# Modulated transformer layer: feed-forward, attention plus windowed pooling, feed-forward

A Trainium2 kernel in raw Bass, and a series of changes to it. Each change is traced through the code, then its result is given.

The kernel runs one layer over 1024 tokens: a gated feed-forward, a mixer with sink attention and windowed pooling, and a second gated feed-forward, with conditioning vectors scaling inputs and gates. Each engine has its own instruction stream, and the feed-forward streams loop over 11 units of two 128-column weight blocks. Weights and activations are split into a high and a low part, and the Tensor engine adds three partial products into the eight banks of `ps`. The Scalar engine makes the high parts and activations, and the Vector engine makes the low parts, residuals, normalisation and softmax steps. Many buffers are reused at fixed addresses, and counted semaphores carry the order between engines and between dependent ops of one engine.

## The inputs

The reference program's inputs, by name, type and shape:

~~~text
x: float32 [1, 1024, 1024]
c: float32 [1, 1024]
w_ada: float32 [1, 1024, 9216]
b_ada: float32 [1, 9216]
ffn1_w1: float32 [1, 1024, 2816]
ffn1_w3: float32 [1, 1024, 2816]
ffn1_w2: float32 [1, 2816, 1024]
ln1_g: float32 [1, 1024]
ln1_b: float32 [1, 1024]
w_in: float32 [1, 1024, 1280]
b_in: float32 [1, 1280]
attn_sinks: float32 [1, 8]
w_pool: float32 [1, 4, 128, 128]
pool_scale: float32 [1, 512]
w_out: float32 [1, 1024, 1024]
b_out: float32 [1, 1024]
ln2_g: float32 [1, 1024]
ln2_b: float32 [1, 1024]
ffn2_w1: float32 [1, 1024, 2816]
ffn2_w3: float32 [1, 1024, 2816]
ffn2_w2: float32 [1, 2816, 1024]
ln3_g: float32 [1, 1024]
ln3_b: float32 [1, 1024]
~~~

## The kernel

This version passes the check below. Parts that the changes do not touch are left out, as marked.

~~~python
import concourse.bass as bass
from concourse import mybir
from contextlib import ExitStack
P = 128
D = 1024
S = 1024
H = 512
KC = D // P
FF = 2816
ITER = FF // (2 * P)
HEAD = 64
NH = 8
WIN = (2, 4, 8, 16)
PAD = 16
ALPHA = 2.0 ** 0.25
EPS = 1e-5
NVEC = 9
IN_W = 1280
IN_PAIRS = 5
OUT_PAIRS = 4
PAIR0 = (0, 2 * ITER + 2 * IN_PAIRS + 2 * OUT_PAIRS)
MIX0 = 2 * ITER
ADA_EARLY = 2
ADA_UNITS = NVEC - ADA_EARLY
V_BADA, V_LN, V_BOUT, V_BIN, V_PS = 0, 72, 120, 128, 138
NV = 142
C_A, C_B, C_AG, C_AB, C_GATE, C_N = 0, 8, 16, 24, 32, 40
Q, K, V, PL = "q", "k", "v", "p"
Z_ORDER = ([(K, 0), (V, 0), (Q, 0), (Q, 1), (Q, 2), (Q, 3), (PL, 0), (PL, 1), (PL, 2), (PL, 3)],
           [(K, 0), (V, 0), (PL, 0), (PL, 1), (PL, 2), (PL, 3), (Q, 0), (Q, 1), (Q, 2), (Q, 3)])
Z_COL = {Q: 0, K: 4, V: 5, PL: 6}
Z_DMAS = {Q: 2, K: 1, V: 1, PL: 1}
NZ = 10
OUT0 = 2 * NZ
OUT_DMAS = 3
def pair_dmas(n):
    if n < MIX0 or n >= PAIR0[1]:
        return 2
    m = 2 * (n - MIX0)
    if m < OUT0:
        return sum(Z_DMAS[Z_ORDER[m // NZ][m % NZ + j][0]] for j in range(2))
    return 2 * OUT_DMAS
def raw_count(n):
    return 16 * sum(pair_dmas(x) for x in range(n % 2, n + 1, 2))
def above(eng, sem, n):
    if not isinstance(n, int) or n > 0:
        eng.wait_ge(sem, n)
def layer(nc, t, o_out):
    f32, f32r, u32 = mybir.dt.float32, mybir.dt.float32r, mybir.dt.uint32
    ALU, ACT, AX = mybir.AluOpType, mybir.ActivationFunctionType, mybir.AxisListType
    cur = [(nc.sbuf_base + 31) // 32 * 32]
    def at(name, shape, dtype, offset=None):
        size = 4
        for x in shape[1:]:
            size *= x
        if offset is None:
            offset = cur[0]
            cur[0] += (size + 31) // 32 * 32
        return nc.alloc_sbuf_tensor_at(name, shape, dtype, offset=offset)
    u_at = cur[0]
    u_hi = at("u_hi", [P, KC, S], f32r)
    u_lo = at("u_lo", [P, KC, S], f32r)
    acc = at("acc", [P, KC, S], f32)
    w_raw = [at(f"w_raw{s}", [P, 2, KC, P], f32) for s in range(2)]
    w_hi = [at(f"w_hi{s}", [P, 2, KC, P], f32r) for s in range(2)]
    w_lo = [at(f"w_lo{s}", [P, 2, KC, P], f32r) for s in range(2)]
    hid = at("hid", [P, 4, PAD + H], f32)
    scratch = at("scratch", [P, 3, D], f32)
    ident = at("ident", [P, P], f32)
    ones = at("ones", [P, P], f32)
    mean_w = at("mean_w", [P, P], f32)
    vec = at("vec", [P, NV], f32)
    mods = at("mods", [P, NVEC * KC], f32)
    coef = at("coef", [P, 4 * C_N], f32)
# ... lines 75 to 89 left out
    x_nat = at("x_nat", [P, S // P, D], f32, over)
    ada_sb = [at(f"ada{v}", [P, KC, D], f32, u_at + v * KC * S * 4) for v in range(ADA_EARLY)]
    x_u32 = at("x_u32", [P, 2, H], f32, over + 4096)
    vec_rows = [at(f"vec_rows{r}", [P, P], f32, cur[0] - 8192 + 512 * r) for r in range(2)]
# ... lines 94 to 102 left out
    pt = at("pt", [P, 2, 4, P], f32)
    pool_in = at("pool_in", [P, 4, PAD + H], f32)
    w_pool = at("w_pool", [P, 4, P], f32)
    own_mask = at("own_mask", [P, P], f32)
    own_t = at("own_t", [P, 2, P], f32)
    inv_cnt = at("inv_cnt", [P, 4, PAD], f32)
    assert cur[0] <= nc.sbuf_usable_end, (cur[0], nc.sbuf_usable_end)
    ctx = ExitStack()
    with ctx:
        ps = ctx.enter_context(nc.psum_tensor("ps", [P, 8, H], f32))
        def sem(name):
            return ctx.enter_context(nc.semaphore(name))
# ... lines 115 to 118 left out
        const_ok, small_ok = sem("const_ok"), sem("small_ok")
        vec_t, vec_ok, cact_ok = sem("vec_t"), sem("vec_ok"), sem("cact_ok")
        mod0_ps, mod_ok, coef_ok = sem("mod0_ps"), sem("mod_ok"), sem("coef_ok")
        x_tr = sem("x_tr")
# ... lines 123 to 133 left out
        sink_in, tab_in, rope_in, mask_ok, sink_ok = sem("sink_in"), sem("tab_in"), sem("rope_in"), sem("mask_ok"), sem("sink_ok")
        shuf_ok, rope_s, rope_c, rope_ok = sem("shuf_ok"), sem("rope_s"), sem("rope_c"), sem("rope_ok")
        v_t, v_ok = sem("v_t"), sem("v_ok")
        pad_ok, win_ok, diff_ok, carry_ok = sem("pad_ok"), sem("win_ok"), sem("diff_ok"), sem("carry_ok")
        pool_done, ph_ok, pl_ok = sem("pool_done"), sem("ph_ok"), sem("pl_ok")
        sc_done, prev_ok, sel_ok, max_ok, neg_ok, sd_ok = (sem(n) for n in ("sc_done", "prev_ok", "sel_ok", "max_ok", "neg_ok", "sd_ok"))
# ... lines 140 to 143 left out
        def tok(h):
            return slice(h * H, (h + 1) * H)
        def new_input(st, c):
            if st == 0:
                return acc[:, c, tok(1)]
            return x_u32[:, c % 2] if st == 1 else scratch[:, 1 + c % 2, 0:H]
        w1 = (t["ffn1_w1"], t["ffn2_w1"])
        w3 = (t["ffn1_w3"], t["ffn2_w3"])
        w2 = (t["ffn1_w2"], t["ffn2_w2"])
        def load_ffn_pair(sp, f, i, j):
            for a, w in enumerate((w1[f], w3[f])):
                src = w.rearrange("(k p) n -> p k n", p=P)[:, :, bass.ds(i * (2 * P) + j * P, P)]
                sp.dma_start(w_raw[j][:, a], src).then_inc(raw_in[j], 16)
        def load_w2(sp, f, i):
            src = w2[f].rearrange("(m j p) n -> m p j n", p=P, j=2)[bass.ds(i, 1)]
            sp.dma_start(w2_raw[:, :, :], src.rearrange("m p j n -> (m p) j n")).then_inc(w2_in, 16)
        def load_mix_pair(sp, n):
            for j in range(2):
                m = 2 * (n - MIX0) + j
                dst = w_raw[n % 2][:, j]
                if m < OUT0:
                    kind, c = Z_ORDER[m // NZ][m % NZ]
                    src = t["w_in"].rearrange("(k p) n -> p k n", p=P)
                    if kind == Q:
                        for a in range(2):
                            col = (4 * a + c) * HEAD
                            sp.dma_start(dst[:, :, a * HEAD:(a + 1) * HEAD], src[:, :, col:col + HEAD]).then_inc(raw_in[n % 2], 16)
                    else:
                        col = (Z_COL[kind] + c) * P
                        sp.dma_start(dst, src[:, :, col:col + P]).then_inc(raw_in[n % 2], 16)
                else:
                    col = (m - OUT0) % KC * P
                    wo = t["w_out"][:, col:col + P]
# ... lines 177 to 183 left out
        def _(sp):
# ... lines 185 to 193 left out
            load_ffn_pair(sp, 0, 0, 1)
            sp.wait_ge(vec_ok, 1)
            load_w2(sp, 0, 0)
            def prefetch(f, i, last=False):
                n = PAIR0[f] + 2 * i
                for j in range(2):
                    sp.wait_ge(wl_ok, n + 1 + j)
                    if not last:
                        load_ffn_pair(sp, f, i + 1, j)
                    elif f == 0:
                        load_mix_pair(sp, MIX0 + j)
                if not last:
                    sp.wait_ge(w2l_ok, (ITER * f + i + 1) * 2)
                    load_w2(sp, f, i + 1)
            with sp.Fori(0, ITER - 1) as i:
                prefetch(0, i)
            prefetch(0, ITER - 1, last=True)
            for n in range(MIX0 + 2, PAIR0[1]):
                sp.wait_ge(wl_ok, n - 1)
                load_mix_pair(sp, n)
            for j in range(2):
                sp.wait_ge(wl_ok, PAIR0[1] + j - 1)
                load_ffn_pair(sp, 1, 0, j)
            sp.wait_ge(yl_ok, 16)
# ... lines 218 to 229 left out
        def _(pool):
# ... lines 231 to 238 left out
            def ada_tiles(i):
                for k in range(KC):
                    above(pool, ada_acc, i * KC + k - 1)
                    pool.dma_start(scratch[:, k % 2, :], wa[:, k, bass.ds(i * D + ADA_EARLY * D, D)]).then_inc(ada_tile[k % 2], 16)
            pool.wait_ge(x_in0[1], 16)
# ... lines 244 to 246 left out
            def power(s):
                pool.wait_ge(ln_veps, s + 1)
                pool.tensor_tensor(rstd, var_eps, half_pow, ALU.pow).then_inc(ln_rstd, 1)
            def rope_tables(h):
                pool.dma_start(rope[:, 0], t["rope_cos"][:, tok(h)]).then_inc(rope_in, 16)
                pool.dma_start(rope[:, 1], t["rope_sin"][:, tok(h)]).then_inc(rope_in, 16)
# ... lines 253 to 266 left out
            power(1)
            pool.wait_ge(rope_ok, 5)
            rope_tables(1)
            for s in range(2, 6):
                power(s)
        def split_product(pe, out, w_h, w_l, x_h, x_l, start, stop):
            pe.matmul(out, w_h, x_h, start=start, stop=False)
            pe.matmul(out, w_h, x_l, start=False, stop=False)
            return pe.matmul(out, w_l, x_h, start=False, stop=stop)
        @block.tensor
        def _(pe):
# ... lines 278 to 284 left out
            def up(f, i, j, h, stage=None, between=None):
                e = 4 * (ITER * f + i) + 2 * h + j
                pe.wait_ge(wl_ok, PAIR0[f] + 2 * i + j + 1)
                above(pe, g_ok, e - 1)
                chunk_product(ps[:, 2 * j], j, 0, h, stage).then_inc(ab_done, 1)
                if between:
                    between()
                chunk_product(ps[:, 2 * j + 1], j, 1, h).then_inc(ab_done, 1)
# ... lines 293 to 303 left out
            def ada_reduce(i):
                pe.wait_ge(ada_acc, KC * i + KC)
                for c in range(KC):
                    mm = pe.matmul(ps[:, 6, c:c + 1], scratch[:, 2, c * P:(c + 1) * P], ones[:, 0:1], start=True, stop=True)
                mm.then_inc(ada_red, 1)
            def mean(s):
                pe.wait_ge(ln_sum, s + 1)
                pe.matmul(ps[:, 6], mean_w[:, :], scratch[:, 0, 0:H], start=True, stop=True).then_inc(ln_mean, 1)
            def variance(s):
                pe.wait_ge(sq_used, KC * (s + 1))
                for b in range(4):
                    mm = pe.matmul(ps[:, 7, b:b + 1], scratch[:, 0, H + b * P:H + (b + 1) * P], mean_w[:, 0:1], start=True, stop=True)
                mm.then_inc(ln_var, 1)
            def spread(s):
                pe.wait_ge(ln_diag, s + 1)
                pe.matmul(ps[:, 7], ones[:, :], scratch[:, 1, 0:H], start=True, stop=True).then_inc(ln_bc, 1)
# ... lines 320 to 323 left out
            pe.transpose(ps[:, 2, 0:P], vec_rows[0][:, :], ident[:, :]).then_inc(vec_t, 1)
            pe.transpose(ps[:, 2, P:NV], vec_rows[1][0:NV - P, :], ident[0:NV - P, 0:NV - P]).then_inc(vec_t, 1)
            def x_transpose(r):
                h, c = r // KC, r % KC
# ... lines 328 to 340 left out
            def ffn(f):
                if f == 0:
                    def more_x(r0, r1):
                        pe.wait_ge(x_in1, 16)
                        for r in range(r0, r1):
                            x_transpose(r)
                    up(0, 0, 0, 0, stage=0, between=lambda: more_x(KC, KC + 4))
                    up(0, 0, 1, 0, between=lambda: more_x(KC + 4, KC + 6))
                    more_x(KC + 6, 2 * KC)
                    up(0, 0, 0, 1, stage=1)
                    up(0, 0, 1, 1)
                    ada_reduce(0)
                    down(0, 0, 0)
                else:
                    pe.wait_ge(o_used, 2 * KC)
                    up(1, 0, 0, 0, stage=4)
                    mean(3)
                    up(1, 0, 1, 0, between=lambda: variance(3))
                    spread(3)
                    down(1, 0, 0)
                    up(1, 0, 0, 1, stage=5)
                    up(1, 0, 1, 1)
                def steady(i, ada):
                    up(f, i, 0, 0)
                    up(f, i, 1, 0)
                    down(f, i - 1, 1)
                    up(f, i, 0, 1)
                    up(f, i, 1, 1)
                    down(f, i, 0)
                    if ada:
                        ada_reduce(i)
                if f == 0:
                    with pe.Fori(1, ADA_UNITS) as i:
                        steady(i, True)
                with pe.Fori(ADA_UNITS if f == 0 else 1, ITER - 1) as i:
                    steady(i, False)
                i, s = ITER - 1, 4 * f
                up(f, i, 0, 0)
                up(f, i, 1, 0)
                down(f, i - 1, 1)
                up(f, i, 0, 1)
                down(f, i, 0)
                up(f, i, 1, 1, between=lambda: mean(s))
                down(f, i, 1, 0, 2)
                variance(s)
                down(f, i, 1, 2, 5)
                spread(s)
                down(f, i, 1, 5, KC)
# ... lines 389 to 400 left out
            def v_transposes(h):
                pe.wait_ge(z_used, NZ * h + 2)
                for b in range(4):
                    mm = pe.transpose(ps[:, 4 + 2 * h, b * P:(b + 1) * P], v_tr[:, b * P:(b + 1) * P], ident[:, :])
                mm.then_inc(v_t, 1)
            def scores(n):
                b, kv = n // 2, n % 2
                pe.wait_ge(rope_ok, 5 if n < 8 else 10)
                above(pe, sel_ok, n)
                rows = slice(kv * HEAD, (kv + 1) * HEAD)
# ... lines 411 to 416 left out
            def transposes(n):
                pe.wait_ge(prob_ok, n + 1)
                for c in range(4):
                    mm = pe.transpose(ps[:, 4, c * P:(c + 1) * P], probs[:, c], ident[:, :])
                mm.then_inc(t_done, 1)
# ... lines 422 to 430 left out
            def pool_mix(r):
                pe.wait_ge(diff_ok, r + 1)
                pe.wait_ge(tab_in, 32)
                above(pe, pl_ok, r)
                pe.matmul(ps[:, 7], w_pool[:, r % 4], hid[:, 2 + r % 2, PAD:], start=True, stop=True).then_inc(pool_done, 1)
            project(0, stage=2)
            project(1)
# ... lines 438 to 499 left out
        def _(act):
            def w_split(n, slot, landed, used):
                if used is not None:
                    act.wait_ge(*used)
                act.wait_ge(raw_in[slot], landed)
                act.activation(w_hi[slot][:, :, :, :], w_raw[slot][:, :, :, :], ACT.Copy).then_inc(wh_ok, 1)
            def w2_split(f, i):
                above(act, f_done, 2 * KC * (ITER * f + i))
                act.wait_ge(w2_in, 16 * (ITER * f + i + 1))
                for j in range(2):
                    act.activation(w2_hi[:, j], w2_raw[:, j], ACT.Copy).then_inc(w2h_ok, 1)
            def silu(f, i, j, h):
                e = 4 * (ITER * f + i) + 2 * h + j
                act.wait_ge(ab_done, 2 * e + 1)
                act.activation(hid[:, j, 0:H], ps[:, 2 * j], ACT.Silu).then_inc(silu_ok, 1)
# ... lines 515 to 553 left out
            def ffn(f):
                st, s = 4 * f, 4 * f - 1
                last = ITER - 1
                if f == 0:
                    for c in range(KC):
                        input_hi(0, c)
                    w_split(1, 1, raw_count(1), None)
                    for c in range(KC):
                        input_hi(1, c)
                        if c == 3:
                            silu(0, 0, 0, 0)
                            gate_hi(0, 0, 0, 0)
                    w2_split(0, 0)
                else:
                    silu(1, 0, 0, 0)
                    gate_hi(1, 0, 0, 0)
                    w2_split(1, 0)
                    squares(3)
                silu(f, 0, 1, 0)
                gate_hi(f, 0, 1, 0)
                if f == 1:
                    for c in range(KC):
                        input_hi(5, c)
                def half1(i):
                    for j in range(2):
                        silu(f, i, j, 1)
                        gate_hi(f, i, j, 1)
                        w_split(None, j, raw_count(PAIR0[f] + j) + 32 * (i + 1),
                                (ab_done, 8 * (ITER * f + i) + 6 + 2 * j))
                def steady(i):
                    for j in range(2):
                        silu(f, i, j, 0)
                        gate_hi(f, i, j, 0)
                    w2_split(f, i)
                    half1(i)
                half1(0)
                with act.Fori(1, last) as i:
                    steady(i)
                for j in range(2):
                    silu(f, last, j, 0)
                    gate_hi(f, last, j, 0)
                w2_split(f, last)
                silu(f, last, 0, 1)
                gate_hi(f, last, 0, 1)
                if f == 0:
                    w_split(MIX0, 0, raw_count(MIX0), (ab_done, 8 * last + 6))
                squares(4 * f)
                silu(f, last, 1, 1)
                gate_hi(f, last, 1, 1)
                if f == 0:
                    w_split(MIX0 + 1, 1, raw_count(MIX0 + 1), (ab_done, 8 * last + 8))
            ffn(0)
            def next_pair(m):
                n = MIX0 + m // 2 + 2
                w_split(n, n % 2, raw_count(n), (z_done, m + 1))
            def drain(m):
# ... lines 610 to 618 left out
                elif kind == V:
                    above(act, v_t, h)
                    dst = v_tr[:, :]
                else:
                    if h == 1:
                        act.wait_ge(carry_ok, c + 1)
                    dst = pool_in[:, c, PAD:]
                col = V_BIN + Z_COL[kind] + c
                act.activation(dst, ps[:, m % 2], ACT.Identity, bias=vec[:, col:col + 1]).then_inc(z_used, 1)
            def v_store(h):
                act.wait_ge(v_t, h + 1)
                act.activation(v_sb[:, 4 * h:4 * h + 4], ps[:, 4 + 2 * h].rearrange("p (b n) -> p b n", b=4), ACT.Copy).then_inc(v_ok, 1)
            def banded(block_of):
                return ps[:, 2:4].rearrange("p b (c k) -> p (b c) k", c=2)[:, :, block_of * P:(block_of + 1) * P]
            def before_scores(n):
                act.wait_ge(sc_done, n + 1)
                if n >= 2:
                    act.activation(probs[:, :, :], banded(0), ACT.Copy).then_inc(prev_ok, 1)
# ... lines 637 to 644 left out
            def attn_hi(n):
                b, rows = n // 2, slice(n % 2 * HEAD, (n % 2 + 1) * HEAD)
                act.wait_ge(pv_done, n + 1)
                act.activation(u_hi[rows, 0:4, b * P:(b + 1) * P], ps[rows, 5].rearrange("p (c q) -> p c q", c=4), ACT.Copy).then_inc(yh_ok, 1)
            def pool_hi(r):
                h, g = r // 4, r % 4
                act.wait_ge(pool_done, r + 1)
                act.activation(u_hi[:, 4 + g, tok(h)], ps[:, 7], ACT.Copy, scale=vec[:, V_PS + g:V_PS + g + 1]).then_inc(ph_ok, 1)
            for c in range(KC):
                input_hi(2, c)
# ... lines 655 to 712 left out
        def _(dve):
            f = f32
            def w_low(slot, n):
                dve.wait_ge(wh_ok, n + 1)
                dve.tensor_tensor(w_lo[slot][:, :, :, :], w_raw[slot][:, :, :, :], w_hi[slot][:, :, :, :].bitcast(f),
                                  ALU.subtract).then_inc(wl_ok, 1)
            def w2_low(f_, i):
                for j in range(2):
                    dve.wait_ge(w2h_ok, 2 * (ITER * f_ + i) + j + 1)
                    dve.tensor_tensor(w2_lo[:, j], w2_raw[:, j], w2_hi[:, j].bitcast(f), ALU.subtract).then_inc(w2l_ok, 1)
            def gated(f_, i, j, h):
                e = 4 * (ITER * f_ + i) + 2 * h + j
                dve.wait_ge(silu_ok, e + 1)
                dve.wait_ge(ab_done, 2 * e + 2)
                above(dve, gl_ok, e - 1)
                dve.tensor_tensor(hid[:, 2 + j, 0:H], hid[:, j, 0:H], ps[:, 2 * j + 1], ALU.mult).then_inc(g_ok, 1)
                dve.wait_ge(gh_ok, e + 1)
                dve.tensor_tensor(g_lo[:, h, j], hid[:, 2 + j, 0:H], g_hi[:, h, j].bitcast(f), ALU.subtract).then_inc(gl_ok, 1)
            def residual(f_, i, h, d0=0, d1=KC):
                cf = C_N * (0 if f_ == 0 else 2) + C_GATE
                for d in range(d0, d1):
                    q = 2 * KC * (ITER * f_ + i) + KC * h + d
                    dve.wait_ge(f_done, q + 1)
                    above(dve, f_used, q + 1 - KC)
                    dve.scalar_tensor_tensor(acc[:, d, tok(h)], ps[:, 4 + d % 2], coef[:, cf + d:cf + d + 1], acc[:, d, tok(h)],
                                             ALU.mult, ALU.add).then_inc(f_used, 1)
            def ada_step(i, k):
                dve.wait_ge(ada_tile[k % 2], 16 * (4 * i + k // 2 + 1))
                if k == 0:
                    above(dve, ada_red, i)
                    dve.tensor_scalar(scratch[:, 2], scratch[:, k % 2], c_act[:, k:k + 1], None, ALU.mult).then_inc(ada_acc, 1)
                else:
                    dve.wait_ge(ada_acc, KC * i + k)
                    dve.scalar_tensor_tensor(scratch[:, 2], scratch[:, k % 2], c_act[:, k:k + 1], scratch[:, 2],
                                             ALU.mult, ALU.add).then_inc(ada_acc, 1)
            def ada_store(i):
                dve.wait_ge(ada_red, i + 1)
                cols = bass.ds(i * KC + ADA_EARLY * KC, KC)
                dve.tensor_tensor(mods[:, cols], ps[:, 6, 0:KC], vec[:, cols], ALU.add).then_inc(mod_ok, 1)
            chain = [0]
            def coef_op(what, *args):
                what(*args).then_inc(coef_ok, 1)
                chain[0] += 1
                dve.wait_ge(coef_ok, chain[0])
            def coefs(st):
                cf = C_N * st
                sh, sc, gt = (mods[:, (3 * st + v) * KC:(3 * st + v + 1) * KC] for v in range(3))
                a, b, ag, ab, gate = (coef[:, cf + x:cf + x + KC] for x in (C_A, C_B, C_AG, C_AB, C_GATE))
                g, beta = (vec[:, V_LN + (2 * (st - 1) + v) * KC:V_LN + (2 * (st - 1) + v + 1) * KC] for v in range(2))
                coef_op(dve.tensor_scalar, a, sc, 1.0, None, ALU.add)
                coef_op(dve.tensor_tensor, b, beta, a, ALU.mult)
# ... lines 764 to 768 left out
                if st == 1:
                    bias = vec[:, V_BOUT:V_BOUT + KC]
                    coef_op(dve.tensor_tensor, small[:, 56:64], gate, bias, ALU.mult)
                    coef_op(dve.tensor_tensor, ab, ab, small[:, 56:64], ALU.add)
                else:
                    coef_op(dve.tensor_scalar, gate, gate, 0.5, None, ALU.mult)
            def total(s):
                h = s % 2
                dve.tensor_reduce(scratch[:, 0, 0:H], acc[:, :, tok(h)].rearrange("p c n -> p n c"), AX.X, ALU.add).then_inc(ln_sum, 1)
            def centre(s):
# ... lines 779 to 781 left out
                def add_square(c):
                    dve.wait_ge(ln_sq, KC * s + c + 1)
                    sq = scratch[:, 1 + c % 2, H:]
                    if c == 0:
                        dve.tensor_copy(sq_sum, sq).then_inc(sq_used, 1)
                    else:
                        dve.wait_ge(sq_used, KC * s + c)
                        dve.tensor_tensor(sq_sum, sq_sum, sq, ALU.add).then_inc(sq_used, 1)
                for c in range(KC):
                    dve.tensor_tensor(acc[:, c, tok(h)], acc[:, c, tok(h)], ps[:, 6], ALU.subtract).then_inc(ln_cent, 1)
                    if c >= 2:
                        add_square(c - 2)
                add_square(KC - 2)
                add_square(KC - 1)
            def deviation(s):
                dve.wait_ge(ln_var, s + 1)
                dve.tensor_scalar(var_eps, ps[:, 7, 0:4], EPS, None, ALU.add).then_inc(ln_veps, 1)
            def diagonal(s):
                dve.wait_ge(ln_rstd, s + 1)
                dve.tensor_tensor(scratch[:, 1, 0:H].rearrange("p (b n) -> p b n", b=4),
                                  ident[:, :].unsqueeze(1).broadcast_to([P, 4, P]),
                                  rstd.unsqueeze(2).broadcast_to([P, 4, P]), ALU.mult).then_inc(ln_diag, 1)
            def input_chunks(st, c0=0, c1=KC, tail=True):
                h, cf = st % 2, C_N * (st // 2)
                def low(c):
                    dve.wait_ge(uh_ok, KC * st + c + 1)
                    dve.tensor_tensor(u_lo[:, c, tok(h)], new_input(st, c), u_hi[:, c, tok(h)].bitcast(f),
                                      ALU.subtract).then_inc(ul_ok, 1)
                for c in range(c0, c1):
                    a, b = (coef[:, cf + x + c:cf + x + c + 1] for x in (C_A, C_B))
                    if st < 2:
                        dve.wait_ge(x_tr, KC * st + c + 1)
                        src = ps[:, 4 + (KC * h + c) % 4]
                    else:
                        s = st - 2
                        if c == 0:
                            dve.wait_ge(ln_bc, s + 1)
                        src = acc[:, c, tok(h)]
                        dve.tensor_tensor(src, src, ps[:, 7], ALU.mult).then_inc(ln_t, 1)
                        dve.wait_ge(ln_t, KC * s + c + 1)
                    above(dve, ul_ok, KC * st + c - 1)
                    dve.tensor_scalar(new_input(st, c), src, a, b, ALU.mult, ALU.add).then_inc(u32_ok, 1)
                    if c >= 1:
                        low(c - 1)
                if c1 == KC:
                    low(KC - 1)
            dve.wait_ge(cact_ok, 1)
            for v in (1, 0):
                for k in range(KC):
                    dve.wait_ge(ada_in[v * KC + k], 16)
                    if k == 0:
                        dve.tensor_scalar(acc[:, v], ada_sb[v][:, k], c_act[:, k:k + 1], None, ALU.mult).then_inc(early_acc[v], 1)
                    else:
                        dve.wait_ge(early_acc[v], k)
                        dve.scalar_tensor_tensor(acc[:, v], ada_sb[v][:, k], c_act[:, k:k + 1], acc[:, v],
                                                 ALU.mult, ALU.add).then_inc(early_acc[v], 1)
            dve.wait_ge(vec_t, 2)
            dve.tensor_copy(vec[:, :], ps[:, 2, 0:NV]).then_inc(vec_ok, 1)
            dve.wait_ge(sink_in, 16)
            dve.tensor_scalar(neg_sinks, sinks, -1.0, None, ALU.mult).then_inc(sink_ok, 1)
            dve.wait_ge(vec_ok, 1)
            dve.wait_ge(mod0_ps, 1)
            dve.tensor_tensor(mods[:, 0:2 * KC], ps[:, 3, 0:2 * KC], vec[:, 0:2 * KC], ALU.add).then_inc(mod_ok, 1)
            dve.wait_ge(mod_ok, 1)
            coef_op(dve.tensor_scalar, coef[:, C_A:C_A + KC], mods[:, KC:2 * KC], 1.0, None, ALU.add)
            coef_op(dve.tensor_copy, coef[:, C_B:C_B + KC], mods[:, 0:KC])
            def ffn(f_):
                last = ITER - 1
                if f_ == 0:
                    input_chunks(0, 0, 1)
                    w_low(0, 0)
                    input_chunks(0, 1, KC)
                    w_low(1, 1)
                    input_chunks(1, 0, 4)
                    gated(0, 0, 0, 0)
                    input_chunks(1, 4, KC)
                    gated(0, 0, 1, 0)
                    for k in range(4):
                        ada_step(0, k)
                    w2_low(0, 0)
                    gated(0, 0, 0, 1)
                    for k in range(4, 6):
                        ada_step(0, k)
                    w_low(0, 2)
                    for k in range(6, KC):
                        ada_step(0, k)
                    gated(0, 0, 1, 1)
                    ada_store(0)
                    dve.wait_ge(mod_ok, 2)
                    coef_op(dve.tensor_scalar, coef[:, C_GATE:C_GATE + KC], mods[:, 2 * KC:3 * KC], 1.0, None, ALU.add)
                    coef_op(dve.tensor_scalar, coef[:, C_GATE:C_GATE + KC], coef[:, C_GATE:C_GATE + KC], 0.5, None, ALU.mult)
                else:
                    total(3)
                    gated(1, 0, 0, 0)
                    w2_low(1, 0)
                    centre(3)
                    deviation(3)
                    diagonal(3)
                    gated(1, 0, 1, 0)
                    input_chunks(5)
                    residual(1, 0, 0)
                def half1(i, ada=False):
                    gated(f_, i, 0, 1)
                    w_low(0, PAIR0[f_] + 2 * i + 2)
                    if ada:
                        for k in range(6, KC):
                            ada_step(i, k)
                    gated(f_, i, 1, 1)
                    if f_ == 0 or not isinstance(i, int):
                        residual(f_, i, 0)
                    w_low(1, PAIR0[f_] + 2 * i + 3)
                if f_ == 0:
                    residual(0, 0, 0)
                    w_low(1, 3)
                else:
                    half1(0)
                def steady(i, ada):
                    gated(f_, i, 0, 0)
                    if ada:
                        for k in range(0, 3):
                            ada_step(i, k)
                    gated(f_, i, 1, 0)
                    residual(f_, i - 1, 1)
                    w2_low(f_, i)
                    if ada:
                        for k in range(3, 6):
                            ada_step(i, k)
                    half1(i, ada)
                    if ada:
                        ada_store(i)
                if f_ == 0:
                    with dve.Fori(1, ADA_UNITS) as i:
                        steady(i, True)
                    dve.wait_ge(mod_ok, 1 + ADA_UNITS)
                    coefs(1)
                    coefs(2)
                with dve.Fori(ADA_UNITS if f_ == 0 else 1, last) as i:
                    steady(i, False)
                s = 4 * f_
                gated(f_, last, 0, 0)
                gated(f_, last, 1, 0)
                residual(f_, last - 1, 1)
                w2_low(f_, last)
                gated(f_, last, 0, 1)
                if f_ == 0:
                    w_low(0, MIX0)
                residual(f_, last, 0)
                dve.wait_ge(f_used, 2 * KC * (ITER * f_ + last) + KC)
                total(s)
                centre(s)
                gated(f_, last, 1, 1)
                residual(f_, last, 1, 0, 2)
                deviation(s)
                diagonal(s)
                residual(f_, last, 1, 2, 5)
                if f_ == 0:
                    w_low(1, MIX0 + 1)
                    input_chunks(2, 0, 3)
                    residual(0, last, 1, 5, KC)
                    input_chunks(2, 3, KC)
                else:
                    last_chunks(0, 0, 3)
                    residual(1, last, 1, 5, KC)
                    last_chunks(0, 3, KC)
            def last_chunks(h, c0, c1):
                s = 4 + h
                for c in range(c0, c1):
                    if c == 0:
                        dve.wait_ge(ln_bc, s + 1)
                    g, b = (vec[:, V_LN + (4 + v) * KC + c:V_LN + (4 + v) * KC + c + 1] for v in range(2))
                    src = acc[:, c, tok(h)]
                    dve.tensor_tensor(src, src, ps[:, 7], ALU.mult).then_inc(ln_t, 1)
                    dve.wait_ge(ln_t, KC * s + c + 1)
                    dve.tensor_scalar(src, src, g, b, ALU.mult, ALU.add).then_inc(fin_ok, 1)
            ffn(0)
            def rotate(r, x):
                h = r // 5
                dve.wait_ge(rope_in, 32 * (h + 1))
                tmp = hid[:, r % 2, 0:H]
                above(dve, rope_ok, r - 1)
                half = HEAD // 8
                swap = [i + half for i in range(half)] + list(range(half)) + list(range(2 * half, 32))
                dve.stream_shuffle(in_=x, out=tmp, mask=swap).then_inc(shuf_ok, 1)
                dve.wait_ge(shuf_ok, r + 1)
                dve.tensor_tensor(tmp, tmp, rope[:, 1], ALU.mult).then_inc(rope_s, 1)
                dve.tensor_tensor(x, x, rope[:, 0], ALU.mult).then_inc(rope_c, 1)
                dve.wait_ge(rope_s, r + 1)
                dve.wait_ge(rope_c, r + 1)
                dve.tensor_tensor(x, x, tmp, ALU.add).then_inc(rope_ok, 1)
            def rotate_unit(m):
                h = m // NZ
                kind, c = Z_ORDER[h][m % NZ]
                dve.wait_ge(z_used, m + 1)
                rotate(5 * h + (0 if kind == K else 1 + c), k_sb[:, tok(h)] if kind == K else q_sb[:, c])
            wins = [0]
            def windows(r):
                h, g = r // 4, r % 4
                unit = NZ * h + Z_ORDER[h].index((PL, g))
                dve.wait_ge(z_used, unit + 1)
                x = pool_in[:, g]
                n, src = 1, x
                steps = g + 1
                order = [3 - r % 2 if (steps - 1 - q) % 2 == 0 else 2 + r % 2 for q in range(steps)]
                above(dve, pool_done, r)
                for q in range(steps):
                    dst = hid[:, order[q]]
                    lo = 2 * n - 1
                    dve.tensor_tensor(dst[:, lo:], src[:, lo:], src[:, lo - n:PAD + H - n], ALU.add).then_inc(win_ok, 1)
                    wins[0] += 1
                    dve.wait_ge(win_ok, wins[0])
                    src, n = dst, 2 * n
                out = hid[:, 2 + r % 2]
                first = PAD if h == 0 else 0
                if h == 0:
                    dve.wait_ge(tab_in, 32)
                    dve.tensor_tensor(out[:, PAD:2 * PAD], src[:, PAD:2 * PAD], inv_cnt[:, g], ALU.mult).then_inc(win_ok, 1)
                    wins[0] += 1
                    dve.wait_ge(win_ok, wins[0])
                    dve.tensor_tensor(out[:, PAD:2 * PAD], out[:, PAD:2 * PAD], x[:, PAD:2 * PAD], ALU.subtract).then_inc(win_ok, 1)
                    wins[0] += 1
                dve.scalar_tensor_tensor(out[:, PAD + first:], src[:, PAD + first:], 1.0 / WIN[g], x[:, PAD + first:],
                                         ALU.mult, ALU.subtract).then_inc(diff_ok, 1)
                if h == 0:
                    dve.wait_ge(diff_ok, r + 1)
                    dve.tensor_copy(x[:, 0:PAD], x[:, H:H + PAD]).then_inc(carry_ok, 1)
            def pool_low(r):
                h, g = r // 4, r % 4
                dve.wait_ge(ph_ok, r + 1)
                dve.scalar_tensor_tensor(u_lo[:, 4 + g, tok(h)], ps[:, 7], vec[:, V_PS + g:V_PS + g + 1],
                                         u_hi[:, 4 + g, tok(h)].bitcast(f), ALU.mult, ALU.subtract).then_inc(pl_ok, 1)
            def softmax(n):
                kv = n % 2
                own = ps[:, 2:4].rearrange("p b (c k) -> p (b c) k", c=2)[:, :, P:2 * P]
                dve.wait_ge(sc_done, n + 1)
                if n < 2:
                    dve.memset(probs[:, :, :], -1e30).then_inc(prev_ok, 1)
                dve.wait_ge(prev_ok, n + 1)
                dve.copy_predicated(out=probs[:, :, :], mask=own_mask[:, :].bitcast(u32).unsqueeze(1).broadcast_to([P, 4, P]),
                                    data=own).then_inc(sel_ok, 1)
                dve.wait_ge(sel_ok, n + 1)
                dve.tensor_reduce(row_max, probs[:, :, :], AX.X, ALU.max).then_inc(max_ok, 1)
                dve.wait_ge(max_ok, n + 1)
                dve.scalar_tensor_tensor(neg_max, row_max, -HEAD ** -0.5, neg_sinks[:, 4 * kv:4 * kv + 4],
                                         ALU.mult, ALU.min).then_inc(neg_ok, 1)
                dve.wait_ge(neg_ok, n + 1)
                dve.tensor_tensor(sink_sh, neg_max, sinks[:, 4 * kv:4 * kv + 4], ALU.add).then_inc(sd_ok, 1)
            def normalise(n):
                dve.wait_ge(exp_ok, 5 * (n + 1))
                dve.tensor_tensor(denom, row_sum, sink_exp, ALU.add).then_inc(den_ok, 1)
                dve.wait_ge(den_ok, n + 1)
                dve.reciprocal(recip, denom).then_inc(rec_ok, 1)
                dve.wait_ge(rec_ok, n + 1)
                dve.tensor_tensor(probs[:, :, :], probs[:, :, :], recip.unsqueeze(2).broadcast_to([P, 4, P]),
                                  ALU.mult).then_inc(prob_ok, 1)
            def masked_t(n):
                dve.wait_ge(t_done, n + 1)
                above(dve, pv_done, n)
                for a in range(2):
                    dve.tensor_tensor(pt[:, a], ps[:, 4].rearrange("p (c q) -> p c q", c=4),
                                      own_t[:, a].unsqueeze(1).broadcast_to([P, 4, P]), ALU.mult).then_inc(pt_ok, 1)
            def attn_low(n):
                b, rows = n // 2, slice(n % 2 * HEAD, (n % 2 + 1) * HEAD)
                dve.wait_ge(yh_ok, n + 1)
                dve.tensor_tensor(u_lo[rows, 0:4, b * P:(b + 1) * P], ps[rows, 5].rearrange("p (c q) -> p c q", c=4),
                                  u_hi[rows, 0:4, b * P:(b + 1) * P].bitcast(f), ALU.subtract).then_inc(yl_ok, 1)
            def out_residual(m):
                d, h = (m - OUT0) % KC, (m - OUT0) // KC
# ... lines 1049 to 1051 left out
            def next_pair(m):
                n = MIX0 + m // 2 + 2
                w_low(n % 2, n)
            dve.wait_ge(f_used, 2 * KC * ITER)
            total(1)
            dve.memset(pool_in[:, :, 0:PAD], 0.0).then_inc(pad_ok, 1)
            next_pair(1)
            centre(1)
# ... lines 1060 to 1065 left out
            next_pair(5)
            input_chunks(3, 0, 4)
            rotate_unit(4)
            next_pair(7)
            input_chunks(3, 4, KC)
            rotate_unit(5)
            dve.wait_ge(sink_ok, 1)
# ... lines 1073 to 1123 left out
            next_pair(OUT0 + KC + 3)
            input_chunks(4, 0, 3)
            out_residual(OUT0 + KC + 4)
            input_chunks(4, 3, 6)
            out_residual(OUT0 + KC + 5)
            next_pair(OUT0 + KC + 5)
            input_chunks(4, 6, KC)
            out_residual(OUT0 + KC + 6)
            out_residual(OUT0 + KC + 7)
# ... lines 1133 to 1141 left out
_PARAMS = ["w_ada", "b_ada", "ffn1_w1", "ffn1_w3", "ffn1_w2", "ln1_g", "ln1_b", "w_in", "b_in", "attn_sinks", "w_pool",
           "pool_scale", "w_out", "b_out", "ln2_g", "ln2_b", "ffn2_w1", "ffn2_w3", "ffn2_w2", "ln3_g", "ln3_b"]
def _tables():
# ... lines 1145 to 1149 left out
    for base in (0, HEAD):
        for sign, at in ((-1.0, 0), (1.0, rot // 2)):
            cos[base + at:base + at + rot // 2] = np.cos(ang)
            sin[base + at:base + at + rot // 2] = sign * np.sin(ang)
    cnt = np.stack([1.0 / np.minimum(np.arange(PAD) + 1, w) for w in WIN])
    return {"rope_cos": cos, "rope_sin": sin,
            "inv_count": np.ascontiguousarray(np.broadcast_to(cnt[None], (P, 4, PAD))).astype(np.float32)}
def kernel(**inputs):
    import numpy as np
    import concourse.bacc as bacc
    from concourse.bass_utils import run_bass_kernel_spmd
    nc = bacc.Bacc("TRN2", target_bir_lowering=False, num_devices=1)
    arrays = {"x": np.ascontiguousarray(inputs["x"]).reshape(S, D), "c": np.ascontiguousarray(inputs["c"])}
    for name in _PARAMS:
        a = np.ascontiguousarray(inputs[name])
        arrays[name] = a if a.ndim == 2 else a.reshape(a.shape[1:])
    arrays.update(_tables())
    t = {name: nc.dram_tensor(name, a.shape, mybir.dt.from_np(a.dtype), kind="ExternalInput").ap() for name, a in arrays.items()}
    out = nc.dram_tensor("out", (S, D), mybir.dt.float32, kind="ExternalOutput").ap()
# ... lines 1169 to 1172 left out
~~~

## The check

Each version is built for the chip and then run in the instruction-level simulator with its race detector on. The run must end, and the outputs must be finite and agree with the reference within bounds. A version can fail by a data race (a PSUM bank conflict among them), a semaphore race, a deadlock, NaN or inf, wrong values, a read of memory that it has not written, or a refusal by the build. The simulator fills memory that was never written with NaN and refuses most reads of bytes that still belong to an earlier tile.

## Change 1, to the kernel above

~~~diff
--- before.py
+++ after.py
@@ -22,8 +22,8 @@
 MIX0 = 2 * ITER
 ADA_EARLY = 2
 ADA_UNITS = NVEC - ADA_EARLY
-V_BADA, V_LN, V_BOUT, V_BIN, V_PS = 0, 72, 120, 128, 138
-NV = 142
+V_BADA, V_LN, V_BOUT, V_BIN, V_PS, V_C = 0, 72, 120, 128, 138, 142
+NV = 150
 C_A, C_B, C_AG, C_AB, C_GATE, C_N = 0, 8, 16, 24, 32, 40
 Q, K, V, PL = "q", "k", "v", "p"
 Z_ORDER = ([(K, 0), (V, 0), (Q, 0), (Q, 1), (Q, 2), (Q, 3), (PL, 0), (PL, 1), (PL, 2), (PL, 3)],
~~~

The change adds the constant `V_C` and raises `NV` from 142 to 150, which widens `vec` and the second `pe.transpose` of `vec_rows`. Two things are to be checked: whether rows 14 to 21 of `vec_rows[1]` are written before that transpose reads them, and whether the buffers placed after `vec` still fit below `nc.sbuf_usable_end` and keep their overlays disjoint while live.

The columns of `vec` are 72 for `V_BADA`, 48 for `V_LN`, 8 for `V_BOUT`, 10 for `V_BIN` and 4 for `V_PS`, together 142. `vec_rows[0]` holds 128 of these rows and `vec_rows[1]` the other 14. With `NV = 150` the second transpose reads `vec_rows[1][0:NV - P, :]`, which is 22 rows. The diff adds constants only, and no load for `V_C`, so rows 14 to 21 keep the NaN of unwritten memory.

The transpose turns each row into a column, so those rows fill `ps[:, 2, 142:150]` on all 128 partitions. After `dve.wait_ge(vec_t, 2)`, `dve.tensor_copy(vec[:, :], ps[:, 2, 0:NV])` reads these eight columns and meets NaN. On a chip they would hold stale values which the diff gives no reader.

For the layout, `vec` grows from 568 to 600 bytes, or 576 to 608 after rounding. Buffers that `at` places after it move 32 bytes together, `ada_sb` at `u_at` stays, and the printed assert guards the end. The NaN decides.

Verdict: it produces NaN or inf.

Result: the version produced NaN or inf.

~~~text
NonfiniteError: ps has 1024 nan elements, 5.333333333333334%
~~~

## Change 2, to the kernel above

~~~diff
--- before.py
+++ after.py
@@ -879,22 +879,12 @@
                     diagonal(3)
                     gated(1, 0, 1, 0)
                     input_chunks(5)
-                    residual(1, 0, 0)
-                def half1(i, ada=False):
-                    gated(f_, i, 0, 1)
-                    w_low(0, PAIR0[f_] + 2 * i + 2)
-                    if ada:
-                        for k in range(6, KC):
-                            ada_step(i, k)
-                    gated(f_, i, 1, 1)
-                    if f_ == 0 or not isinstance(i, int):
-                        residual(f_, i, 0)
-                    w_low(1, PAIR0[f_] + 2 * i + 3)
-                if f_ == 0:
-                    residual(0, 0, 0)
-                    w_low(1, 3)
-                else:
-                    half1(0)
+                residual(f_, 0, 0)
+                def half1(i):
+                    for j in range(2):
+                        gated(f_, i, j, 1)
+                        w_low(j, PAIR0[f_] + 2 * i + 2 + j)
+                half1(0)
                 def steady(i, ada):
                     gated(f_, i, 0, 0)
                     if ada:
@@ -904,9 +894,10 @@
                     residual(f_, i - 1, 1)
                     w2_low(f_, i)
                     if ada:
-                        for k in range(3, 6):
+                        for k in range(3, KC):
                             ada_step(i, k)
-                    half1(i, ada)
+                    half1(i)
+                    residual(f_, i, 0)
                     if ada:
                         ada_store(i)
                 if f_ == 0:
~~~

The change makes `half1` a plain loop of `gated` and `w_low`, calls `half1(0)` for both values of `f_`, and moves `residual(f_, i, 0)` and the last `ada_step` calls out of it. Two things are to be checked: whether each `gated` and `w_low` of iteration 0 is issued exactly once per `ffn`, and whether nothing `half1(i)` waits for depends on `residual(f_, i, 0)`.

For `f_ == 0` the prologue still contains `gated(0, 0, 0, 1)`, `w_low(0, 2)` and `gated(0, 0, 1, 1)`. After `residual(f_, 0, 0)` the new `half1(0)` issues all three again. For `f_ == 1` each is issued once.

In `gated(0, 0, 0, 1)` `e` is 2. The first pass waits for `gh_ok` to reach 3, so at the second pass that count is already there, as are `silu_ok` 3, `ab_done` 6 and `gl_ok` 1. The repeated multiply writes `hid[:, 2, 0:H]`, and the subtract right behind it reads `hid[:, 2, 0:H]` with its `gh_ok` wait already met. The Trainium skill, page "VectorE: DVE Perf Modes", says such back-to-back reads are not safe without a semaphore. This is a data race. The repeated `w_low(0, 2)` would also raise `wl_ok` once too often, but it is issued later.

For the second place, `half1(i)` waits on `silu_ok`, `ab_done`, `gl_ok`, `gh_ok` and `wh_ok`. In the Tensor engine's `steady`, both `h = 1` calls of `up` precede `down(f, i, 0)`, so `residual(f_, i, 0)` holds none of them back.

Verdict: it fails with a data race.

Result: the version failed with a data race.

~~~text
RaceCondition: Single-core race (core 0)
READ(hid_58) without proper synchronization with prior op WRITE(hid_58) which is DVE instruction #86, but this READ is only synchronized with DVE instructions through #83.
Prior Instruction I-5571 : DVE TensorTensor wait:S[gl_ok]>=1 out=[dt.float32@hid_58_set+1056:[[2112, 128], [1, 512]]] in=[dt.float32@hid_58_set:[[2112, 128], [1, 512]], dt.float32@ps_set+512:[[4096, 128], [1, 512]]] op=AluOpType.mult  update:S[g_ok]++1
Current Instruction I-5573 : DVE TensorTensor wait:S[gh_ok]>=3 out=[dt.float32r@g_lo_69_set+1024:[[2048, 128], [1, 512]]] in=[dt.float32@hid_58_set+1056:[[2112, 128], [1, 512]], dt.float32@g_hi_68_set+1024:[[2048, 128], [1, 512]]] op=AluOpType.subtract  update:S[gl_ok]++1
~~~

## Change 3, to the kernel above

~~~diff
--- before.py
+++ after.py
@@ -958,7 +958,6 @@
                 h = r // 5
                 dve.wait_ge(rope_in, 32 * (h + 1))
                 tmp = hid[:, r % 2, 0:H]
-                above(dve, rope_ok, r - 1)
                 half = HEAD // 8
                 swap = [i + half for i in range(half)] + list(range(half)) + list(range(2 * half, 32))
                 dve.stream_shuffle(in_=x, out=tmp, mask=swap).then_inc(shuf_ok, 1)
@@ -997,12 +996,10 @@
                     dve.tensor_tensor(out[:, PAD:2 * PAD], src[:, PAD:2 * PAD], inv_cnt[:, g], ALU.mult).then_inc(win_ok, 1)
                     wins[0] += 1
                     dve.wait_ge(win_ok, wins[0])
-                    dve.tensor_tensor(out[:, PAD:2 * PAD], out[:, PAD:2 * PAD], x[:, PAD:2 * PAD], ALU.subtract).then_inc(win_ok, 1)
-                    wins[0] += 1
+                    dve.tensor_tensor(out[:, PAD:2 * PAD], out[:, PAD:2 * PAD], x[:, PAD:2 * PAD], ALU.subtract)
                 dve.scalar_tensor_tensor(out[:, PAD + first:], src[:, PAD + first:], 1.0 / WIN[g], x[:, PAD + first:],
                                          ALU.mult, ALU.subtract).then_inc(diff_ok, 1)
                 if h == 0:
-                    dve.wait_ge(diff_ok, r + 1)
                     dve.tensor_copy(x[:, 0:PAD], x[:, H:H + PAD]).then_inc(carry_ok, 1)
             def pool_low(r):
                 h, g = r // 4, r % 4
~~~

The change drops the `rope_ok` wait before `stream_shuffle` in `rotate`, and in `windows` the `win_ok` increment of the subtract and the `diff_ok` wait before the carry copy. Two things are to be checked: whether `rotate(r - 2)` has finished reading `hid[:, r % 2]` before it is rewritten, and whether `diff_ok` and `carry_ok` cover the subtract's write of `out` and reads of `pool_in`.

`rotate(r)` and `rotate(r - 2)` share `hid[:, r % 2, 0:H]`, and the last reader there is the add of `rotate(r - 2)`. Behind that add `rotate(r - 1)` issues its own ops and waits for `shuf_ok`, `rope_s` and `rope_c` to reach `r`. The Trainium skill, page "PSUM — Partial Sum Buffer", gives VectorE a strict FIFO queue, so these counts stand behind the add, and the shuffle overwrites a slot already read.

In `windows` at `h == 0` the subtract writes `out[:, 16:32]`, and the `scalar_tensor_tensor` queued behind it writes `out[:, 32:]` and raises `diff_ok`. `pool_mix` waits for `diff_ok` at `r + 1`, so both writes precede its read. `wins[0] += 1` goes with the dropped increment, so later `win_ok` waits still match.

The carry copy writes `x[:, 0:16]`, while those two ops read `x[:, 16:32]` and `x[:, 32:]`. The first window add read columns 0 to 15, and its `win_ok` was awaited. `carry_ok` is raised by the copy, last in the queue, before the Scalar engine refills `pool_in[:, c, PAD:]`.

Verdict: it passes the check.

Result: the version passed the check.

## Change 4, to the kernel above

~~~diff
--- before.py
+++ after.py
@@ -848,24 +848,15 @@
             def ffn(f_):
                 last = ITER - 1
                 if f_ == 0:
-                    input_chunks(0, 0, 1)
-                    w_low(0, 0)
-                    input_chunks(0, 1, KC)
+                    input_chunks(0)
                     w_low(1, 1)
                     input_chunks(1, 0, 4)
                     gated(0, 0, 0, 0)
                     input_chunks(1, 4, KC)
+                    w2_low(0, 0)
+                    for k in range(KC):
+                        ada_step(0, k)
                     gated(0, 0, 1, 0)
-                    for k in range(4):
-                        ada_step(0, k)
-                    w2_low(0, 0)
-                    gated(0, 0, 0, 1)
-                    for k in range(4, 6):
-                        ada_step(0, k)
-                    w_low(0, 2)
-                    for k in range(6, KC):
-                        ada_step(0, k)
-                    gated(0, 0, 1, 1)
                     ada_store(0)
                     dve.wait_ge(mod_ok, 2)
                     coef_op(dve.tensor_scalar, coef[:, C_GATE:C_GATE + KC], mods[:, 2 * KC:3 * KC], 1.0, None, ALU.add)
~~~

The change reorders the first Vector prologue, running `input_chunks(0)` whole and all `ada_step` calls before `gated(0, 0, 1, 0)`, and deletes `w_low(0, 0)`, `w_low(0, 2)` and the two `h = 1` `gated` calls. Two things are to be checked: whether `w_lo[0]` is written and `wl_ok` reaches every count that `up` awaits, and whether `g_lo[:, 1]` is written for iteration 0 before `down` reads it.

`w_low(0, 0)` was the only write of `w_lo[0]` for block 0. The prologue's first `w_low` is now `w_low(1, 1)`, which waits for `wh_ok` 2, writes `w_lo[1]` and raises `wl_ok` to 1. On the Tensor engine `up(0, 0, 0, 0)` waits for `wl_ok` at `PAIR0[0] + 0 + 0 + 1`, which is 1. A count names no slot, so the write of slot 1 lets it through. Its product takes slot 0, and the third matmul of `split_product` uses the low weights. It reads `w_lo[0]`, which holds memory never written.

A deadlock stands behind this. `up(0, 0, 1, 0)` needs `wl_ok` 2, whose next increment is `w_low(1, 3)`; that is queued after `gated(0, 0, 1, 0)`, which waits for `ab_done` 4 from this same `up`. The read comes first, because `up(0, 0, 0, 0)` precedes it.

The `h = 1` calls wrote `g_lo[:, 1, 0]` and `g_lo[:, 1, 1]`, and for `f_ == 0` the code calls no `half1(0)`. Those halves are missing for `down(0, 0, 1)` too, but execution stops at `w_lo[0]`.

Verdict: it reads memory that it has not written, or goes out of bounds.

Result: the version read memory that it had not written, or went out of bounds.

~~~text
RuntimeError: Attempt to read data for sbuf tensor w_lo0_56 (id: 13) accessed memory that's uninitialized
~~~
